# A change to a kernel

A Trainium2 kernel in Tile for eight cores. Each change is traced through the code before it is run; then its result is given, and at the end why.

## The inputs

From the reference program:

~~~python
D_MODEL = 1024
BATCH = 1
SEQ = 256
DEPTH = 2
PLE_DIM = 256
EPS = 1e-6
N_ATTN_HEADS = 8
N_BUCKETS = 32
MAX_DISTANCE = 128
SC_WIDTH = D_MODEL // 2
CONV_WIDTH = 3
SWA_HEADS = N_ATTN_HEADS
SWA_KV_HEADS = 2
SWA_HEAD_DIM = (D_MODEL // 2) // SWA_HEADS
SWA_WINDOW = 128
SWA_BLOCK = 128
SWA_Q_WIDTH = SWA_HEADS * SWA_HEAD_DIM
SWA_KV_WIDTH = SWA_KV_HEADS * SWA_HEAD_DIM
D_IN_EVEN = 3 * SC_WIDTH + SWA_Q_WIDTH + 2 * SWA_KV_WIDTH
MOBA_HEADS = N_ATTN_HEADS
MOBA_HEAD_DIM = D_MODEL // MOBA_HEADS
MOBA_BLOCK = 256
MOBA_TOPK = 3
MOBA_Q_CHUNK = 32
D_FF = ((8 * D_MODEL // 3 + 127) // 128) * 128
N_EXPERTS = 8
TOP_K = 2
D_FF_EXPERT = 7 * D_MODEL // 2
N_EVEN = (DEPTH + 1) // 2
N_ODD = DEPTH // 2
kernel_name = "hybrid_conv_swa_moba_moe_trunk"
_drawn_inputs = setup_float32
def setup_float32(seed: int = 0) -> dict:
    key = jax.random.key(0)
    ks = iter(jax.random.split(key, 40))
    f32 = jnp.float32
    def dense(shape, fan_in):
        return jax.random.normal(next(ks), shape, f32) * (fan_in ** -0.5)
    def gain(shape):
        return 1.0 + 0.05 * jax.random.normal(next(ks), shape, f32)
    return {
        "x": jax.random.normal(next(ks), (BATCH, SEQ, D_MODEL), f32),
        "p": jax.random.normal(next(ks), (DEPTH, BATCH, SEQ, PLE_DIM), f32),
        "rel_bias": 0.5 * jax.random.normal(next(ks), (N_BUCKETS, N_ATTN_HEADS), f32),
        "final_norm": gain((D_MODEL,)),
        "e_norm_mix": gain((N_EVEN, D_MODEL)),
        "e_w_in": dense((N_EVEN, D_MODEL, D_IN_EVEN), D_MODEL),
        "e_conv_w": dense((N_EVEN, CONV_WIDTH, SC_WIDTH), CONV_WIDTH),
        "e_sinks": 0.5 * jax.random.normal(next(ks), (N_EVEN, SWA_HEADS), f32),
        "e_w_out": dense((N_EVEN, SC_WIDTH + SWA_Q_WIDTH, D_MODEL), SC_WIDTH + SWA_Q_WIDTH),
        "e_norm_ffn": gain((N_EVEN, D_MODEL)),
        "e_ffn_gate": dense((N_EVEN, D_MODEL, D_FF), D_MODEL),
        "e_ffn_up": dense((N_EVEN, D_MODEL, D_FF), D_MODEL),
        "e_ffn_down": dense((N_EVEN, D_FF, D_MODEL), D_FF),
        "e_norm_ple": gain((N_EVEN, D_MODEL)),
        "e_ple_gate": dense((N_EVEN, D_MODEL, D_MODEL), D_MODEL),
        "e_ple_proj": dense((N_EVEN, PLE_DIM, D_MODEL), PLE_DIM),
        "o_norm_mix": gain((N_ODD, D_MODEL)),
        "o_w_qkv": dense((N_ODD, D_MODEL, 3 * D_MODEL), D_MODEL),
        "o_w_o": dense((N_ODD, D_MODEL, D_MODEL), D_MODEL),
        "o_norm_ffn": gain((N_ODD, D_MODEL)),
        "o_router": dense((N_ODD, D_MODEL, N_EXPERTS), D_MODEL),
        "o_exp_gate": dense((N_ODD, N_EXPERTS, D_MODEL, D_FF_EXPERT), D_MODEL),
        "o_exp_up": dense((N_ODD, N_EXPERTS, D_MODEL, D_FF_EXPERT), D_MODEL),
        "o_exp_down": dense((N_ODD, N_EXPERTS, D_FF_EXPERT, D_MODEL), D_FF_EXPERT),
        "o_norm_ple": gain((N_ODD, D_MODEL)),
        "o_ple_gate": dense((N_ODD, D_MODEL, D_MODEL), D_MODEL),
        "o_ple_proj": dense((N_ODD, PLE_DIM, D_MODEL), PLE_DIM),
    }
def setup_float32(seed=0):
    import zlib
    import numpy as np
    out = dict(_drawn_inputs(seed))
    spreads = {}
    factors = {'e_sinks': 4.742, 'o_norm_ple': 66.872, 'e_norm_ple': 3.262, 'o_norm_mix': 2.96}
    for name, (base, spread) in spreads.items():
        noise = np.random.default_rng([zlib.crc32(name.encode()), seed]).standard_normal(out[name].shape)
        drawn = base * np.exp(spread * noise) if base else spread * noise
        out[name] = jnp.asarray(drawn.astype(out[name].dtype))
    for name, factor in factors.items():
        out[name] = (out[name] * factor).astype(out[name].dtype)
    return out
def setup_inputs():
    return {k: jnp.asarray(v).astype(jnp.bfloat16) for k, v in setup_float32(0).items()}
~~~

## The kernel

This version passes the check below. Parts that the changes do not touch are left out, as marked.

~~~python
import math
import numpy as np
import concourse.bass as bass
from concourse import mybir
BF = mybir.dt.bfloat16
F32 = mybir.dt.float32
FH = mybir.dt.float16
U32 = mybir.dt.uint32
I32 = mybir.dt.int32
ACTF = mybir.ActivationFunctionType
ALU = mybir.AluOpType
AX = mybir.AxisListType
C8 = ("core_a", "core_b", "hbm")
G8 = [list(range(8))]
NEG = -1.0e30
EPS = 1e-6
def input_shard_spec():
    return {
        "e_ffn_gate": (None, None, C8),
        "e_ffn_up": (None, None, C8),
        "e_ffn_down": (None, C8, None),
        "o_w_o": (None, C8, None),
        "o_exp_gate": (None, C8, None, None),
        "o_exp_up": (None, C8, None, None),
        "o_exp_down": (None, C8, None, None),
    }
def _bucket(d):
    d = np.maximum(d, 0).astype(np.int32)
    me = 16
    sc = np.log(np.maximum(d, me).astype(np.float32) / np.float32(me)) / np.float32(math.log(128 / me))
    large = np.minimum(me + (sc * np.float32(32 - me)).astype(np.int32), 31)
    return np.where(d < me, d, large)
def _consts():
    import ml_dtypes
    x = np.arange(384)
    d = 255 - x
    oh = np.zeros((33, 768))
    for i, hi in enumerate((128, 256)):
        ok = (d >= 0) & (d < hi)
        b = np.where(ok, _bucket(d), 32)
        oh[b, i * 384 + x] = 1.0
    return oh.astype(ml_dtypes.bfloat16)
def kernel(tc, ins, outs):
    nc = tc.nc
    out = outs[0]
    CAP = 96
    oh_d = nc.inline_tensor(_consts(), name="c_oh")
    V, S, T, GP, SY = nc.vector, nc.scalar, nc.tensor, nc.gpsimd, nc.sync
    def allgather(dst, src, pat, **sizes):
        with tc.collective(replica_groups=G8, shared_outs=[dst], sems=1) as cc:
            (r,) = cc.sems
            inc = cc.remote_dma_broadcast_einops(dst, src, remote_sem=r, repeat=pat, sizes=sizes or None)
            cc.wait_inc(r, inc, acquire=[dst])
    def reduce_exchange(dst, src):
        with tc.collective(replica_groups=G8, shared_outs=[dst[:]], sems=1) as cc:
            (r,) = cc.sems
            inc = 0
            for g in range(2):
                inc += cc.remote_dma_broadcast_einops(dst[64 * g:64 * g + 64], src[:, 4 * g:4 * g + 4, :], remote_sem=r, rearrange="R (S p) m f -> S (m p) R f")
            cc.wait_inc(r, inc, acquire=[dst[:]])
    KB8 = 8192
    with tc.manual_schedule(engines={mybir.EngineType.SP, mybir.EngineType.Activation, mybir.EngineType.PE, mybir.EngineType.DVE}), tc.sbuf_pool(name="W", bufs=1) as wpool, tc.sbuf_pool(name="P", bufs=1) as pool, tc.psum_pool(name="PS", bufs=2) as psp:
        _n = [0]
        regions = {"M": [6 * KB8, 99008], "F": [99008, 118272], "E": [118272, 138752], "Q": [138752, 21 * KB8], "G": [0, 3 * KB8]}
        def wtile(shape, dt, off, name):
            _n[0] += 1
            return wpool.tile(shape, dt, name=name + str(_n[0]), offset=off)
        def ra(region, shape, dt=BF, name="e"):
            n = int(np.prod(shape[1:])) * (4 if dt == F32 else 2)
            n = (n + 31) // 32 * 32
            r = regions[region]
            assert r[0] + n <= r[1], (region, name, r, n)
            off = r[0]
            r[0] += n
            return wtile(shape, dt, off, name)
        def sb(shape, dt=BF, name=None, tag=None, bufs=1):
            _n[0] += 1
            nm = (name or "t") + str(_n[0])
            return pool.tile(shape, dt, name=nm, tag=tag or nm, bufs=bufs)
        def wk(name="wk"):
            return sb([128, 256], F32, name=name, tag="wk", bufs=3)
        def tiny(shape, dt=F32, name="ty"):
            return sb(shape, dt, name=name, tag="tiny%d%s" % (int(np.prod(shape[1:])), "h" if dt == FH else ""), bufs=8)
        def xlt(name="xl"):
            return sb([128, 256], FH, name=name, tag="xl", bufs=3)
        def xch(name, dt=FH):
            return sb([128, 8, 256], dt, name=name, tag="xch", bufs=2)
        def snd(name):
            return sb([128, 8, 256], FH, name=name, tag="snd", bufs=1)
        def hnew():
            return sb([128, 256], F32, name="h", tag="h", bufs=2)
        def psA(shape, dt=F32):
            return psp.tile(shape, dt, tag="A", bufs=4, name="psA")
        def psB(shape, dt=F32):
            return psp.tile(shape, dt, tag="B", bufs=1, name="psB")
        def psC(shape, dt=F32):
            return psp.tile(shape, dt, tag="C", bufs=2, name="psC")
        dum = sb([128, 128], name="dum")
        V.memset(dum[:], 0.0)
        dps = psp.tile([128, 512], F32, tag="D", bufs=1, name="psD")
        d0 = dum[:, 0:1]
        def warm(n, w=512):
            for _ in range(n):
                T.matmul(dps[:, 0:w], dum[:], bass.AP(tensor=d0.tensor, offset=d0.offset, ap=[list(d0.ap[0]), [0, w // 128], [1, 128]]), start=True, stop=True)
# ... lines 105 to 108 left out
        iota = pack[:, 512:768]
# ... lines 110 to 117 left out
        GP.iota(iota, pattern=[[1, 256]], base=1, channel_multiplier=0, allow_small_or_imprecise_dtypes=True)
# ... lines 119 to 122 left out
        def rmsL(h, gain, dst, mid=None):
            sq = wk()
            ss = tiny([128, 1])
            V.scalar_tensor_tensor(out=sq[:], in0=h[:], scalar=1.0, in1=h[:], op0=ALU.mult, op1=ALU.mult, accum_out=ss[:])
            ps = psC([128, 1])
            if mid is None:
                warm(3)
            T.matmul(ps[:], gm[:], ss[:], start=True, stop=True)
            if mid is None:
                warm(3)
            hg = wk()
            V.tensor_tensor(out=hg[:, 0:160], in0=h[:, 0:160], in1=gain[:, 0:160], op=ALU.mult)
            V.tensor_tensor(out=hg[:, 160:256], in0=h[:, 160:256], in1=gain[:, 160:256], op=ALU.mult)
            if mid is not None:
                mid()
            rs = tiny([128, 1])
            S.activation(out=rs[:], in_=ps[:], func=ACTF.Ln, bias=epsc[:])
            S.activation(out=rs[:], in_=rs[:], func=ACTF.Exp, scale=-0.5)
            S.activation(out=dst[:, 160:256], in_=hg[:, 160:256], func=ACTF.Copy, scale=rs[:])
            return rs, V.tensor_scalar(out=dst[:, 0:160], in0=hg[:, 0:160], scalar1=rs[:], scalar2=None, op0=ALU.mult)
        def rescale(rs):
            c16 = tiny([128, 1], FH)
            V.tensor_scalar(out=c16[:], in0=rs[:], scalar1=6.2e-5, scalar2=None, op0=ALU.max)
            V.tensor_copy(c32[:], c16[:])
            V.reciprocal(ic[:], c32[:])
            V.tensor_scalar(out=D32[:], in0=id16[:], scalar1=c32[:], scalar2=None, op0=ALU.mult)
            V.tensor_scalar(out=D16[:], in0=id16[:], scalar1=c32[:], scalar2=None, op0=ALU.mult)
        def after(n):
            for _ in range(n):
                i = V.memset(one1[:, 0:1], 1.0)
            return i
        def transL(xn, dst, vec_only=False):
            for s in range(2):
                ps = psC([128, 128], FH)
                T.transpose(ps[:], xn[:, s * 128:(s + 1) * 128], id16[:])
                i = (S.copy if s == 0 and not vec_only else V.tensor_copy)(out=dst[:, s * 128:(s + 1) * 128], in_=ps[:])
            return i
        def sumL(recv, h_old, loads=0):
            ps = psA([128, 256])
            for r in range(8):
                i = T.matmul(ps[:], ident, recv[:, r, :], start=(r == 0), stop=(r == 7))
                if r == 0 and loads:
                    issue(loads, i)
            h = hnew()
            i = V.tensor_tensor(out=h[:], in0=ps[:], in1=h_old[:], op=ALU.add)
            return h, i
        def agview(ag):
            return ag[:].rearrange("p r (s j t u) -> p s j t r u", s=2, j=4, t=2)
        def send_partial(lhs_list, rhs_list, send):
            sv = send[:].rearrange("p (j t) f -> p t j f", t=2)
            n = len(lhs_list)
            regs = [(t, hf, psA([128, 512])) for hf in range(2) for t in (1, 0)]
            for i in range(n - 1):
                for t, hf, ps in regs:
                    T.matmul(ps[:], lhs_list[i](t), rhs_list[i][:, hf * 512:(hf + 1) * 512], start=(i == 0), stop=False)
            for t, hf, ps in regs:
                T.matmul(ps[:], lhs_list[n - 1](t), rhs_list[n - 1][:, hf * 512:(hf + 1) * 512], start=(n == 1), stop=True)
                eng = V.tensor_copy if t == 1 else S.copy
                i_ = eng(out=sv[:, t, 2 * hf:2 * hf + 2, :], in_=ps[:].rearrange("p (j f) -> p j f", j=2))
            return i_
        def att_bias(H, ncol):
            L = []
            for t in (1, 0):
                lo = 128 if t == 0 else 0
                w, nk = ncol - lo, 256 - lo
                ps = psA([128, 260])
                T.matmul(ps[:, 0:w], anti, H[:, lo:ncol], start=True, stop=False)
                L.append((t, w, nk, ps))
            return L
        def att_logits(L, qT, kT):
            for t, w, nk, ps in L:
                T.matmul(ps[:, 0:nk], qT[:, t * 128:(t + 1) * 128], kT[:, 0:nk], start=False, stop=True)
            return L
        def attention(L, vtok, opart, hd, dst, mid=None, late=None):
            PT = sb([128, 3, 128], FH, name="PT", tag="PT")
# ... lines 198 to 231 left out
        def rs_of(h):
            sq = wk()
            ss = tiny([128, 1])
            V.scalar_tensor_tensor(out=sq[:], in0=h[:], scalar=1.0, in1=h[:], op0=ALU.mult, op1=ALU.mult, accum_out=ss[:])
            ps = psC([128, 1])
            T.matmul(ps[:], gm[:], ss[:], start=True, stop=True)
            rs = tiny([128, 1])
            S.activation(out=rs[:], in_=ps[:], func=ACTF.Ln, bias=epsc[:])
            S.activation(out=rs[:], in_=rs[:], func=ACTF.Exp, scale=-0.5, bias=lnh[:])
            return rs
        def hT_start(h, stop=False):
            L = []
            for s in range(2):
                ps = psA([128, 128])
                T.matmul(ps[:], h[:, s * 128:(s + 1) * 128], D32[:], start=True, stop=stop)
                L.append(ps)
            return L
        def hT_add(L, recv):
            for s in range(2):
                for r in range(8):
                    T.matmul(L[s][:], recv[:, r, s * 128:(s + 1) * 128], D16[:], start=False, stop=(r == 7))
        def hT_gain(L, n, dst):
            for s in range(2):
                b = gT[:, 8 * n + s:8 * n + s + 1]
                gv = bass.AP(tensor=b.tensor, offset=b.offset, ap=[list(b.ap[0]), [2, 4], [0, 32]])
                V.tensor_tensor(out=dst[:, s * 128:(s + 1) * 128].rearrange("p (j u) -> p j u", j=4), in0=L[s][:].rearrange("p (j u) -> p j u", j=4), in1=gv, op=ALU.mult)
        def ple(L, n, wgt, pple, h, recv=None):
            if recv is not None:
                hT_add(L, recv)
            rs = rs_of(h)
            S.preload_act_table_set("silu_and_others")
            xT = xlt()
            hT_gain(L, n, xT)
            rc = tiny([128, 1])
            V.tensor_tensor(out=rc[:], in0=rs[:], in1=ic[:], op=ALU.mult)
            ps = psA([128, 256])
            for j in range(4):
                for s in range(2):
                    for jj in range(4):
                        k = 2 * jj + s
                        T.matmul(ps[32 * j:32 * j + 32, :], xT[:, s * 128 + jj * 32:s * 128 + jj * 32 + 32], wgt[:, k, j * 256:(j + 1) * 256],
                                 start=(s == 0 and jj == 0), stop=(s == 1 and jj == 3), tile_position=(0, 32 * j))
            th = wk()
            S.activation(out=th[:], in_=ps[:], func=ACTF.Tanh, scale=rc[:])
            S.preload_act_table_set("natural_log_exp_and_others")
            g1 = wk()
            V.scalar_tensor_tensor(out=g1[:], in0=th[:], scalar=1.0, in1=pple[:], op0=ALU.add, op1=ALU.mult)
            h2 = hnew()
            i = V.tensor_tensor(out=h2[:], in0=g1[:], in1=h[:], op=ALU.add)
            return h2, i
        def gate(dma, on):
            if on is not None:
                tc.add_manual_dep(dma.ins, on.ins.name, mybir.DependencyInfo(mybir.DependencyClass.Sync, mybir.DependencyReason.DATA), reason="pace")
        def pple_load(i, pown, gpid):
            psrc = ins["p"][i, 0].rearrange("(t r u) f -> r t u f", t=2, r=8)
            GP.dma_start(out=pown[:], in_=psrc[bass.ds(gpid, 1)].squeeze(0))
        def pple_of(pown, wproj):
            ps = psC([128, 2, 32], BF)
            for k in range(2):
                T.transpose(ps[:, k, :], pown[:, k * 128:(k + 1) * 128], ident[0:32, 0:32])
            pT = sb([128, 2, 32], name="pT", tag="pT")
            V.tensor_copy(pT[:], ps[:])
            pp = psA([128, 256])
            for j in range(4):
                for k in range(2):
                    T.matmul(pp[32 * j:32 * j + 32, :], pT[:, k, :], wproj[:, k, j * 256:(j + 1) * 256], start=(k == 0), stop=(k == 1), tile_position=(0, 32 * j))
            r = sb([128, 256], F32, name="pple")
            S.activation(out=r[:], in_=pp[:], func=ACTF.Copy, scale=0.5)
            return r
        queue = []
        def issue(n, on=None):
            while n > 0 and queue:
                size, go = queue[0]
                if go.__code__.co_argcount == 0:
                    queue.pop(0)
                    n -= size
                    dma = go()
                else:
                    k = min(size, n, 4)
                    dma = go(size, k)
                    n -= k
                    queue[0] = (size - k, go)
                    if size == k:
                        queue.pop(0)
                gate(dma, on)
                on = None
        def qdma(out_, in_, size=4):
            queue.append((size, lambda: SY.dma_start(out=out_, in_=in_)))
        def qple(tile_, src):
            sv = src.rearrange("(k p) c -> p k c", p=128)
            dv = tile_[:]
            def go(left, k):
                lo = 16 - left
                if lo % 2 or k == 1:
                    c = slice((lo % 2) * 512, (lo % 2) * 512 + 512)
                    d = SY.dma_start(out=dv[:, lo // 2, c], in_=sv[:, lo // 2, c])
                    if k > 1:
                        go(left - 1, k - 1)
                    return d
                n = k // 2
                d = SY.dma_start(out=dv[:, lo // 2:lo // 2 + n, :], in_=sv[:, lo // 2:lo // 2 + n, :])
                if k % 2:
                    go(left - 2 * n, 1)
                return d
            queue.append((16, go))
        def qchunk(lst, c, unit, kind):
            def go(left, k):
                if lst[c] is None:
                    lst[c] = wtile([128, 8, 512], BF, unit * KB8, "w" + kind)
                lo = 8 - left
                if kind == "d":
                    i0 = c * 8 + lo
                    n = min(k, 28 - i0 % 28)
                    src = ins["o_exp_down"][0, 0].rearrange("(b p) d -> p b d", p=128)
                    for o, m in ((0, n), (n, k - n)):
                        if m:
                            h_, b0 = (i0 + o) // 28, (i0 + o) % 28
                            i = SY.dma_start(out=lst[c][:, lo + o:lo + o + m, :], in_=src[:, b0:b0 + m, h_ * 512:h_ * 512 + 512])
                            d = d if o else i
                    return d
                nm = "o_exp_gate" if kind == "g" else "o_exp_up"
                src = ins[nm][0, 0].rearrange("(k p) f -> p k f", p=128)[:, lo:lo + k, c * 512:(c + 1) * 512]
                return SY.dma_start(out=lst[c][:, lo:lo + k, :], in_=src)
            queue.append((8, go))
        send = snd("send")
        if True:
            S.preload_act_table_set("natural_log_exp_and_others")
            x = ra("M", [128, 2, 1024], name="x")
            xr = ins["x"][0].rearrange("(t p) d -> p t d", p=128)
            S.dma_start(out=x[:, 0, :], in_=xr[:, 0, :])
            SY.dma_start(out=x[:, 1, :], in_=xr[:, 1, :])
            gm1 = ra("M", [1, 1024], name="gm1")
            S.dma_start(out=gm1[:], in_=ins["e_norm_mix"][0:1, :])
            oh = ra("M", [33, 768], name="oh")
            S.dma_start(out=oh[:], in_=oh_d[:, :])
            pid = SY.partition_id()
            gpid = GP.partition_id()
            rb = ra("M", [33, 2], name="rb")
            V.memset(rb[:], NEG)
            SY.dma_start(out=rb[0:32, 0:1], in_=ins["rel_bias"][:, bass.ds(pid, 1)])
            gsb = ra("M", [1, 768], name="gsb")
            one1 = sb([1, 128], name="one1")
            V.memset(one1[:], 1.0)
            id16 = sb([128, 128], FH, name="id16")
            V.tensor_copy(id16[:], ident)
            for a in range(4):
                b0 = ident[32 * a:32 * a + 32, 32 * a:32 * a + 1]
                bv = bass.AP(tensor=b0.tensor, offset=b0.offset, ap=[list(b0.ap[0]), [0, 4], [1, 32]])
                V.tensor_scalar(out=gm[32 * a:32 * a + 32, :].rearrange("p (b v) -> p b v", b=4), in0=bv, scalar1=1.0 / 1024, scalar2=None, op0=ALU.mult)
            D32 = sb([128, 128], F32, name="D32")
            D16 = sb([128, 128], FH, name="D16")
# ... lines 383 to 386 left out
            for hh in range(2):
                gp_ = psA([128, 512])
                T.matmul(gp_[:], one1[:], gm1[:, hh * 512:(hh + 1) * 512], start=True, stop=True)
                gps.append(gp_)
            pgs = []
            for i in range(2):
# ... lines 393 to 406 left out
            dcw = ra("M", [64, 3, 64], name="dcw")
            x0 = ra("M", [128, 256], name="x0")
            xsrc = ins["x"][0].rearrange("(t r u) (j f) -> r j t u f", t=2, r=8, j=4)
            for j in range(4):
                GP.dma_start(out=x0[32 * j:32 * j + 32, :], in_=xsrc[bass.ds(gpid, 1), j].squeeze(0))
            g4 = ra("M", [4, 4, 256], name="g4")
            for i, nm in enumerate(("e_norm_ffn", "o_norm_mix", "o_norm_ffn")):
                GP.dma_start(out=g4[:, i, :], in_=ins[nm][0].rearrange("(j f) -> j f", j=4))
            GP.dma_start(out=g4[:, 3, :], in_=ins["final_norm"].rearrange("(j f) -> j f", j=4))
            pown0 = sb([32, 256], name="pown")
            pown1 = sb([32, 256], name="pown")
            pple_load(0, pown0, gpid)
            pple_load(1, pown1, gpid)
            g_ffn0, g_mix1 = ra("Q", [128, 256], name="gain"), ra("Q", [128, 256], name="gain")
            g_ffn1, g_fin = sb([128, 256], name="gain"), sb([128, 256], name="gain")
            g24 = ra("Q", [24, 128], name="g24")
            for i, nm in enumerate(("e_norm_ple", "o_norm_ple", "o_norm_ffn")):
                GP.dma_start(out=g24[8 * i:8 * i + 8, :], in_=ins[nm][0].rearrange("(c p) -> c p", p=128))
            gT = sb([128, 24], F32, name="gT")
            wr32 = sb([128, 8, 8], F32, name="wr32")
            wr = ra("M", [8, 1024], name="wr")
            GP.dma_start(out=wr[:], in_=ins["o_router"][0].rearrange("(c p) e -> c (p e)", c=8))
            wout = ra("M", [128, 1024], name="wout")
            for hf in range(2):
                SY.dma_start(out=wout[64 * hf:64 * hf + 64, :], in_=ins["e_w_out"][0, bass.ds(pid * 64 + 512 * hf, 64), :])
            wfg = ra("F", [128, 8, 352], name="wfg")
            wfu = ra("F", [128, 8, 352], name="wfu")
            SY.dma_start(out=wfg[:], in_=ins["e_ffn_gate"][0].rearrange("(k p) c -> p k c", p=128))
            wfd = ra("F", [128, 3, 1024], name="wfd")
            qdma(wfd[:, 0:2, :], ins["e_ffn_down"][0, 0:256, :].rearrange("(b p) d -> p b d", p=128))
            qdma(wfd[0:96, 2, :], ins["e_ffn_down"][0, 256:352, :], 2)
            wpg = ra("E", [128, 8, 1024], name="wpg")
            wpp = ra("E", [128, 2, 1024], name="wpp")
            qdma(wpp[:], ins["e_ple_proj"][0].rearrange("(k p) c -> p k c", p=128))
            qple(wpg, ins["e_ple_gate"][0])
            wqkv = ra("Q", [128, 8, 3, 128], name="wqkv")
            qsrc = ins["o_w_qkv"][0].rearrange("(k p) c -> p k c", p=128)
            for i in range(3):
                qdma(wqkv[:, :, i, :], qsrc[:, :, bass.ds(i * 1024 + pid * 128, 128)])
            wo = ra("Q", [128, 1024], name="wo")
            qdma(wo[:], ins["o_w_o"][0], 2)
            for c in range(7):
                qchunk(wg, c, 2 * c, "g")
                qchunk(wu, c, 2 * c + 1, "u")
            for c in range(7):
                qchunk(wd, c, 14 + c, "d")
            xT = ra("M", [128, 8, 256], FH, name="xT")
            xn = ra("M", [128, 2, 1024], FH, name="xn")
            rss = []
            for t in range(2):
                ss = tiny([128, 1])
                if t == 0:
                    S.activation(out=xn[:, t, :], in_=x[:, t, :], func=ACTF.Square, accum_out=ss[:])
                else:
                    V.scalar_tensor_tensor(out=xn[:, t, :], in0=x[:, t, :], scalar=1.0, in1=x[:, t, :], op0=ALU.mult, op1=ALU.mult, accum_out=ss[:])
                rs = tiny([128, 1])
                ms = tiny([128, 1])
                S.activation(out=ms[:], in_=ss[:], func=ACTF.Ln, bias=epsc[:], scale=1.0 / 1024)
                S.activation(out=rs[:], in_=ms[:], func=ACTF.Exp, scale=-0.5)
                rss.append(rs)
            warm(1)
            for t in range(2):
# ... lines 469 to 510 left out
            def conv():
                V.tensor_tensor(out=cu[:], in0=zu[0:64, :], in1=cs[:], op=ALU.mult)
                V.tensor_copy(out=vt[:], in_=zv[:])
                yc = psA([64, 256])
                for i in range(3):
                    d = i
                    T.matmul(yc[:, d:256], dcw[:, 2 - i, :], cu[:, 0:256 - d], start=(i == 0), stop=(i == 2))
                return yc
            def conv_out(yc):
                V.tensor_tensor(out=mixT[0:64, :], in0=yc[:], in1=bs[:], op=ALU.mult)
            attention(Lg, vt, 64, 64, mixT, mid=conv, late=conv_out)
            si = send_partial([lambda t: mixT[:, t * 128:(t + 1) * 128]], [wout], send)
            issue(5, si)
            recv = xch("recv")
            reduce_exchange(recv, send)
            gains = (g_ffn0, g_mix1, g_ffn1, g_fin)
            def gain(i):
                ps = psA([128, 256])
                T.matmul(ps[:], sel4[:], g4[:, i, :], start=True, stop=True)
                (S.copy if i % 2 else V.tensor_copy)(out=gains[i][:], in_=ps[:])
            gain(0)
            warm(6)
            h, hi = sumL(recv, x0, 7)
            xl = xlt()
            rs, _ = rmsL(h, g_ffn0, xl)
            xlT = xlt()
            ti = transL(xl, xlT)
            issue(28, after(7))
            rescale(rs)
            gps_ = psC([128, 24], BF)
            T.transpose(gps_[:], g24[:], ident[0:24, 0:24])
            wps = psC([128, 8, 8], BF)
# ... lines 543 to 554 left out
            for b in range(3):
                m = 128 if b < 2 else 96
                ps = (psA if b < 2 else psB)([128, 2, 256])
                for g, w in ((0, wfg), (1, wfu)):
                    for k in range(8):
                        T.matmul(ps[0:m, g, :], w[:, k, b * 128:b * 128 + m], av[:, k % 2, k // 2], start=(k == 0), stop=(k == 7))
                th = wk()
                S.activation(out=th[0:m], in_=ps[0:m, 0, :], func=ACTF.Silu)
                ai = V.tensor_tensor(out=act[0:m, b, :], in0=th[0:m], in1=ps[0:m, 1, :], op=ALU.mult)
            S.preload_act_table_set("natural_log_exp_and_others")
            mk = lambda b, m: (lambda t: act[0:m, b, t * 128:(t + 1) * 128])
            send2 = snd("send2")
            si = send_partial([mk(0, 128), mk(1, 128), mk(2, 96)], [wfd[:, 0, :], wfd[:, 1, :], wfd[0:96, 2, :]], send2)
            issue(5, si)
            warm(7)
            recv2 = xch("recv2")
            reduce_exchange(recv2, send2)
            pple0 = pple_of(pown0, wpp)
            hL = hT_start(h)
            h, hi = sumL(recv2, h, 18)
            h, hi = ple(hL, 0, wpg, pple0, h, recv2)
            xl = xlt()
            rs, _ = rmsL(h, g_mix1, xl)
            xlT = xlt()
            ti = transL(xl, xlT)
            issue(22, after(7))
            rescale(rs)
# ... lines 582 to 604 left out
            def vtrans():
                for t in range(2):
                    T.transpose(pvt[:, t, :], vT[:, t * 128:(t + 1) * 128], id16[:])
                V.tensor_copy(out=vt[:], in_=pvt[:])
# ... lines 609 to 619 left out
        if True:
            xl = xlt()
            pl_ = psC([32, 8])
            def route():
                x32 = wk()
                hT_gain(hL, 2, x32)
                for k in range(8):
                    o = (k % 2) * 128 + (k // 2) * 32
                    T.matmul(pl_[:], x32[:, o:o + 32], wr32[:, k, :], start=(k == 0), stop=(k == 7))
            rs, ni = rmsL(h, g_ffn1, xl, mid=route)
            rc = tiny([128, 1])
            V.tensor_tensor(out=rc[:], in0=rs[:], in1=ic[:], op=ALU.mult)
            xa = xch("xa")
            gc = sb([128, 2], F32, name="gc")
            with tc.collective(replica_groups=G8, shared_outs=[xa[:], gc[:]], sems=2) as cc:
                inc0 = cc.remote_dma_broadcast_einops(xa[:], xl[:], remote_sem=cc.sems[0], repeat="R (m p) f -> S (R p) m f", sizes={"p": 16})
                top = sb([32, 8], F32, name="top")
                V.max(out=top[:], in_=pl_[:])
                gap = tiny([32, 1])
                V.tensor_tensor(out=gap[:], in0=top[:, 1:2], in1=top[:, 0:1], op=ALU.subtract)
                e21 = sb([32, 1], F32, name="e21")
                S.activation(out=e21[:], in_=gap[:], func=ACTF.Exp, scale=rc[0:32])
                idx = sb([32, 8], U32, name="idx")
                V.max_index(out=idx[:], in_max=top[:], in_values=pl_[:])
                idf = sb([32, 2], F32, name="idf")
                V.tensor_scalar(out=idf[:], in0=idx[:, 0:2], scalar1=1.0, scalar2=None, op0=ALU.add)
                den = sb([32, 1], F32, name="den")
                V.tensor_scalar(out=den[:], in0=e21[:], scalar1=1.0, scalar2=None, op0=ALU.add)
                ga = sb([32, 8], F32, name="ga")
                V.tensor_scalar(out=ga[:], in0=iota[0:32, 0:8], scalar1=idf[:, 0:1], scalar2=None, op0=ALU.is_equal)
                gb = sb([32, 8], F32, name="gb")
                V.tensor_scalar(out=gb[:], in0=iota[0:32, 0:8], scalar1=idf[:, 1:2], scalar2=e21[:], op0=ALU.is_equal, op1=ALU.mult)
                gw = sb([32, 1], F32, name="gw")
                V.reciprocal(gw[:], den[:])
                gab = sb([32, 8], F32, name="gab")
                gti = V.tensor_tensor(out=gab[:], in0=ga[:], in1=gb[:], op=ALU.add)
                gt = sb([32, 8], F32, name="gt")
                V.tensor_scalar(out=gt[:], in0=gab[:], scalar1=gw[:], scalar2=None, op0=ALU.mult)
                warm(11)
                issue(1000, gti)
                rescale(rs)
                inc1 = cc.remote_dma_broadcast_einops(gc[:], gt[:], remote_sem=cc.sems[1], rearrange="R (t p) S -> S (R p) t", sizes={"t": 2})
                cc.wait_inc(cc.sems[0], inc0, acquire=[xa[:]])
                cc.wait_inc(cc.sems[1], inc1, acquire=[gc[:]])
            S.preload_act_table_set("silu_and_others")
            maskb = sb([128, 2], name="maskb")
            V.tensor_scalar(out=maskb[:], in0=gc[:], scalar1=0.0, scalar2=None, op0=ALU.is_gt)
            pp = psC([128, 2])
            T.matmul(pp[:], upper, maskb[:], start=True, stop=False)
            T.matmul(pp[:, 1:2], ones, maskb[:, 0:1], start=False, stop=True)
            pcnt = psC([128, 1])
            for t in range(2):
# ... lines 672 to 674 left out
            pos = sb([128, 2], F32, name="pos")
            V.tensor_copy(pos[:], pp[:])
            warm(3)
            xe2 = sb([128, 8, 64], FH, name="xe2")
# ... lines 679 to 694 left out
            def scatter_sel():
                for t in range(2):
                    V.tensor_scalar(out=selg[:, t, :], in0=iota[:, 0:CAP], scalar1=pos[:, t:t + 1], scalar2=gc[:, t:t + 1], op0=ALU.is_equal, op1=ALU.mult)
                pst = psC([128, 2, 128], FH)
                for t in range(2):
                    T.transpose(pst[0:CAP, t, :], selg[:, t, :], id16[:])
                V.tensor_copy(sgT[0:CAP], pst[0:CAP])
            actm = sb([128, 28, CAP], FH, name="actm", tag="actm")
            for b in range(14):
# ... lines 704 to 708 left out
                        for k in range(8):
                            T.matmul(pz[:, i, :], w[f0 // 512][:, k, f0 % 512:f0 % 512 + 128], xe[:, k, :], start=(k == 0), stop=(k == 7))
                th = sb([128, 2, CAP], F32, name="thm", tag="wk", bufs=3)
                S.activation(out=th[:], in_=pg[:], func=ACTF.Silu)
                if b == 3:
                    scatter_sel()
                V.tensor_tensor(out=actm[:, b * 2:b * 2 + 2, :], in0=th[:], in1=pu[:], op=ALU.mult)
            wpp = ra("G", [128, 2, 1024], name="wpp")
            wpg = ra("G", [128, 8, 1024], name="wpg")
            qdma(wpp[:], ins["o_ple_proj"][0].rearrange("(k p) c -> p k c", p=128))
            qple(wpg, ins["o_ple_gate"][0])
            issue(12)
            ysb = ra("G", [128, 1024], FH, name="ysb")
            yT = ra("G", [128, 8, CAP], FH, name="yT")
            send4 = snd("send4")
            recv4 = xch("recv4")
            sv4 = send4[:].rearrange("p (j t) f -> p t j f", t=2)
            def y_turn(g, yps):
                (V.tensor_copy if g else S.copy)(out=yT[:, 4 * g:4 * g + 4, :], in_=yps[:])
            def y_trans(g):
                pty = psC([128, 4, 128], FH)
                for m in range(4):
                    T.transpose(pty[0:CAP, m, :], yT[:, g * 4 + m, :], id16[:])
                pf = pty[0:CAP].rearrange("p m f -> p (m f)")
                o = g * 512
                V.tensor_copy(out=ysb[0:CAP, o:o + 256], in_=pf[:, 0:256])
                S.copy(out=ysb[0:CAP, o + 256:o + 512], in_=pf[:, 256:512])
            def y_scatter(g):
                o = g * 512
                for t in (1, 0):
                    ps = psA([128, 512])
                    T.matmul(ps[:], sgT[0:CAP, t, :], ysb[0:CAP, o:o + 512], start=True, stop=True)
                    i_ = (V.tensor_copy if t == 1 else S.copy)(out=sv4[:, t, 2 * g:2 * g + 2, :], in_=ps[:].rearrange("p (j f) -> p j f", j=2))
                return i_
            with tc.collective(replica_groups=G8, shared_outs=[recv4[:], ovs[:]], sems=2) as cc:
                inc = 0
                incf = cc.remote_dma_broadcast_einops(ovs[:], ovf[:], remote_sem=cc.sems[1], repeat="R p f -> S p (R f)")
                for g in range(2):
                    yps = psA([128, 4, CAP])
                    for b in range(28):
                        if g == 1 and b == 3:
                            y_trans(0)
                        if g == 1 and b == 7:
                            y_scatter(0)
                            inc += cc.remote_dma_broadcast_einops(recv4[0:64], send4[:, 0:4, :], remote_sem=cc.sems[0], rearrange="R (S p) m f -> S (m p) R f")
                        i = g * 28 + b
                        for m in range(4):
                            T.matmul(yps[:, m, :], wd[i // 8][:, i % 8, m * 128:(m + 1) * 128], actm[:, b, :], start=(b == 0 and m == 0), stop=(b == 27 and m == 3))
                    y_turn(g, yps)
                y_trans(1)
                warm(1)
                si = y_scatter(1)
                S.preload_act_table_set("natural_log_exp_and_others")
                issue(100, si)
                inc += cc.remote_dma_broadcast_einops(recv4[64:128], send4[:, 4:8, :], remote_sem=cc.sems[0], rearrange="R (S p) m f -> S (m p) R f")
                cc.wait_inc(cc.sems[0], inc, acquire=[recv4[:]])
                cc.wait_inc(cc.sems[1], incf, acquire=[ovs[:]])
            warm(7)
            pple1 = pple_of(pown1, wpp)
            hL = hT_start(h)
            hm, hi = sumL(recv4, h)
            fin = sb([128, 28 * CAP], BF, name="fin", tag="actm")
            fin = fin[:, 0:2048].rearrange("p (m f) -> p m f", m=8)
            def finish(L, wpg, recv=None):
                h, hi = ple(L, 1, wpg, pple1, hm, recv)
                xl = sb([128, 256], BF, name="xfin", tag="xl", bufs=3)
                rmsL(h, g_fin, xl)
                with tc.collective(replica_groups=G8, shared_outs=[fin], sems=2) as cc:
                    for g in range(2):
                        inc = cc.remote_dma_broadcast_einops(fin[:, 4 * g:4 * g + 4, :], xl[64 * g:64 * g + 64, :], remote_sem=cc.sems[g], repeat="R (m p) f -> S (R p) m f", sizes={"p": 16})
                    for g in range(2):
                        cc.wait_inc(cc.sems[g], inc, acquire=[fin[:, 4 * g:4 * g + 4, :]])
            def spill():
                lost = [None, None, None]
                for i, (nm, c) in enumerate((("o_exp_gate", 0), ("o_exp_up", 0), ("o_exp_gate", 1))):
                    lost[i] = wtile([128, 8, 512], BF, i * KB8, "wl")
                    SY.dma_start(out=lost[i][:], in_=ins[nm][0, 0].rearrange("(k p) f -> p k f", p=128)[:, :, c * 512:(c + 1) * 512])
                lg, lu = [lost[0], lost[2]] + wg[2:], [lost[1]] + wu[1:]
                V.memset(send4[:], 0.0)
                cuts = [(CAP, 64), (CAP + 64, 64), (CAP + 128, 128 - CAP)]
                xs = [xe[:, :, 0:64], xe2[:], xe[:, :, 64:192 - CAP]]
                px = [tiny([128, 2]) for _ in cuts]
                for (o, n), x_, p_ in zip(cuts, xs, px):
                    V.tensor_scalar(out=p_[:], in0=pos[:], scalar1=float(-o), scalar2=None, op0=ALU.add)
                    for t in range(2):
                        V.tensor_scalar(out=sel[:, t, 0:n], in0=iota[:, 0:n], scalar1=p_[:, t:t + 1], scalar2=mask[:, t:t + 1], op0=ALU.is_equal, op1=ALU.mult)
                    for k in range(8):
                        ps = psA([128, 64])
                        for t in range(2):
                            T.matmul(ps[:, 0:n], xa[:, (k // 2) * 2 + t, (k % 2) * 128:(k % 2) * 128 + 128], sel[:, t, 0:n], start=(t == 0), stop=(t == 1))
                        V.tensor_copy(x_[:, k, :], ps[:, 0:n])
                act2 = xch("act2")
                for (o, n), x_, p_ in zip(cuts, xs, px):
                    sgx = sb([128, 3, 128], FH, name="sgx", tag="PT")
                    psx = psC([128, 2, 128], FH)
                    for t in range(2):
                        V.tensor_scalar(out=selg[:, t, 0:n], in0=iota[:, 0:n], scalar1=p_[:, t:t + 1], scalar2=gc[:, t:t + 1], op0=ALU.is_equal, op1=ALU.mult)
                        T.transpose(psx[0:n, t, :], selg[:, t, 0:n], id16[:])
                    V.tensor_copy(sgx[0:n, 0:2, :], psx[0:n])
                    ax = act2[:].rearrange("p a b -> p (a b)")[:, 0:28 * n].rearrange("p (b c) -> p b c", c=n)
                    for f in range(28):
                        pgu = psA([128, 2, 64])
                        for g, w in ((0, lg), (1, lu)):
                            for k in range(8):
                                T.matmul(pgu[:, g, 0:n], w[f // 4][:, k, (f % 4) * 128:(f % 4) * 128 + 128], x_[:, k, :], start=(k == 0), stop=(k == 7))
                        thx = sb([128, 64], F32, name="thx", tag="wk", bufs=3)
                        S.activation(out=thx[:, 0:n], in_=pgu[:, 0, 0:n], func=ACTF.Silu)
                        V.tensor_tensor(out=ax[:, f, :], in0=thx[:, 0:n], in1=pgu[:, 1, 0:n], op=ALU.mult)
                    for g in range(2):
                        ps = psA([128, 512])
                        for b in range(28):
                            i = g * 28 + b
                            T.matmul(ps[0:n, :], ax[:, b, :], wd[i // 8][:, i % 8, :], start=(b == 0), stop=(b == 27))
                        yx = sb([128, 512], FH, name="yx", tag="wk", bufs=3)
                        V.tensor_copy(yx[0:n, :], ps[0:n, :])
                        for t in range(2):
                            ps2 = psA([128, 512])
                            T.matmul(ps2[:], sgx[0:n, t, :], yx[0:n, :], start=True, stop=True)
                            d = sv4[:, t, 2 * g:2 * g + 2, :]
                            V.tensor_tensor(out=d, in0=ps2[:].rearrange("p (j f) -> p j f", j=2), in1=d, op=ALU.add)
                recv5 = xch("recv5")
                reduce_exchange(recv5, send4)
                ps = psA([128, 256])
                for r in range(8):
                    T.matmul(ps[:], ident, recv5[:, r, :], start=(r == 0), stop=(r == 7))
                V.tensor_tensor(out=hm[:], in0=ps[:], in1=hm[:], op=ALU.add)
                wpg2 = wtile([128, 8, 1024], BF, KB8, "wpg")
                SY.dma_start(out=wpg2[:], in_=ins["o_ple_gate"][0].rearrange("(k p) c -> p k c", p=128))
                finish(hT_start(hm, True), wpg2)
            finish(hL, wpg, recv4)
            flag = sb([1, 1], I32, name="flag")
            V.tensor_reduce(out=flag[:], in_=ovs[:], axis=AX.X, op=ALU.max)
            over = nc.values_load(flag[0:1, 0:1], min_val=0, max_val=1)
            with tc.If(over > 0):
                spill()
            ov = out[0].rearrange("(t p) (j f) -> p j t f", t=2, j=4)
            for g in range(2):
                for t in range(2):
                    SY.dma_start(out=ov[:, 2 * g:2 * g + 2, t, :], in_=fin[:, 4 * g:4 * g + 4, :].rearrange("p (j t) f -> p j t f", t=2)[:, :, t, :])
~~~

## The check

Each version is built for the chip and then run in the instruction-level simulator with its race detector on. The run must end, and the outputs must be finite and agree with the reference within bounds. A version can fail by a data race, a semaphore race, a deadlock, NaN or inf, wrong values, a read of memory that it has not written, or a refusal by the build. The simulator fills memory that was never written with NaN and refuses most reads of bytes that still belong to an earlier tile. Tile gives a tile its slot at its first write; tiles of one tag take their slots in the order in which the code first writes them, while other ready work may be reordered; a deadlock over slots is found when the kernel is built. The race detector takes semaphore waits and drains, with what follows from them, as order. Queue order serves between TensorE's matmuls and transposes, except in the row-tile case below; on another engine it does not order a compute instruction's write after an earlier compute instruction's read, whatever the distance. It also counts as data races, when nothing orders them, two engines on one PSUM bank and 32-partition quadrant, reads included; two matmuls from different row tiles of one tiling mode into one bank and quadrant; and two Pool instructions in which different Q7 cores both read or both write the same 16 partitions, the cores being counted from each operand's start partition. A wait on an engine's compute instruction covers its earlier compute instructions. Most reads of SBUF or PSUM bytes last written under another tensor's name are refused, padding included.

## Change 1, to the kernel above

~~~diff
--- before.py
+++ after.py
@@ -255,7 +255,7 @@
                 b = gT[:, 8 * n + s:8 * n + s + 1]
                 gv = bass.AP(tensor=b.tensor, offset=b.offset, ap=[list(b.ap[0]), [2, 4], [0, 32]])
                 V.tensor_tensor(out=dst[:, s * 128:(s + 1) * 128].rearrange("p (j u) -> p j u", j=4), in0=L[s][:].rearrange("p (j u) -> p j u", j=4), in1=gv, op=ALU.mult)
-        def ple(L, n, wgt, pple, h, recv=None):
+        def ple(L, n, wgt, pple, h, recv=None, late=None):
             if recv is not None:
                 hT_add(L, recv)
             rs = rs_of(h)
@@ -271,6 +271,8 @@
                         k = 2 * jj + s
                         T.matmul(ps[32 * j:32 * j + 32, :], xT[:, s * 128 + jj * 32:s * 128 + jj * 32 + 32], wgt[:, k, j * 256:(j + 1) * 256],
                                  start=(s == 0 and jj == 0), stop=(s == 1 and jj == 3), tile_position=(0, 32 * j))
+            if late is not None:
+                pple = late()
             th = wk()
             S.activation(out=th[:], in_=ps[:], func=ACTF.Tanh, scale=rc[:])
             S.preload_act_table_set("natural_log_exp_and_others")
@@ -285,38 +287,42 @@
         def pple_load(i, pown, gpid):
             psrc = ins["p"][i, 0].rearrange("(t r u) f -> r t u f", t=2, r=8)
             GP.dma_start(out=pown[:], in_=psrc[bass.ds(gpid, 1)].squeeze(0))
-        def pple_of(pown, wproj):
+        def pple_t(pown):
             ps = psC([128, 2, 32], BF)
             for k in range(2):
                 T.transpose(ps[:, k, :], pown[:, k * 128:(k + 1) * 128], ident[0:32, 0:32])
             pT = sb([128, 2, 32], name="pT", tag="pT")
-            V.tensor_copy(pT[:], ps[:])
+            V.tensor_scalar(out=pT[:], in0=ps[:], scalar1=0.5, scalar2=None, op0=ALU.mult)
+            return pT
+        def pple_mm(pT, wproj):
             pp = psA([128, 256])
             for j in range(4):
                 for k in range(2):
                     T.matmul(pp[32 * j:32 * j + 32, :], pT[:, k, :], wproj[:, k, j * 256:(j + 1) * 256], start=(k == 0), stop=(k == 1), tile_position=(0, 32 * j))
+            return pp
+        def pple_keep(pp):
             r = sb([128, 256], F32, name="pple")
-            S.activation(out=r[:], in_=pp[:], func=ACTF.Copy, scale=0.5)
+            S.copy(out=r[:], in_=pp[:])
             return r
         queue = []
         def issue(n, on=None):
             while n > 0 and queue:
-                size, go = queue[0]
+                size, go, most = queue[0]
                 if go.__code__.co_argcount == 0:
                     queue.pop(0)
                     n -= size
                     dma = go()
                 else:
-                    k = min(size, n, 4)
+                    k = min(size, n, most)
                     dma = go(size, k)
                     n -= k
-                    queue[0] = (size - k, go)
+                    queue[0] = (size - k, go, most)
                     if size == k:
                         queue.pop(0)
                 gate(dma, on)
                 on = None
         def qdma(out_, in_, size=4):
-            queue.append((size, lambda: SY.dma_start(out=out_, in_=in_)))
+            queue.append((size, lambda: SY.dma_start(out=out_, in_=in_), size))
         def qple(tile_, src):
             sv = src.rearrange("(k p) c -> p k c", p=128)
             dv = tile_[:]
@@ -333,7 +339,7 @@
                 if k % 2:
                     go(left - 2 * n, 1)
                 return d
-            queue.append((16, go))
+            queue.append((16, go, 4))
         def qchunk(lst, c, unit, kind):
             def go(left, k):
                 if lst[c] is None:
@@ -352,7 +358,11 @@
                 nm = "o_exp_gate" if kind == "g" else "o_exp_up"
                 src = ins[nm][0, 0].rearrange("(k p) f -> p k f", p=128)[:, lo:lo + k, c * 512:(c + 1) * 512]
                 return SY.dma_start(out=lst[c][:, lo:lo + k, :], in_=src)
-            queue.append((8, go))
+            if kind == "d" and c == 6:
+                queue.append((4, lambda left, k: go(left + 4, k), 4))
+                queue.append((4, go, 1))
+            else:
+                queue.append((8, go, 4))
         send = snd("send")
         if True:
             S.preload_act_table_set("natural_log_exp_and_others")
@@ -364,6 +374,10 @@
             S.dma_start(out=gm1[:], in_=ins["e_norm_mix"][0:1, :])
             oh = ra("M", [33, 768], name="oh")
             S.dma_start(out=oh[:], in_=oh_d[:, :])
+            wfg = ra("F", [128, 8, 352], name="wfg")
+            wfu = ra("F", [128, 8, 352], name="wfu")
+            fgs = ins["e_ffn_gate"][0].rearrange("(k p) c -> p k c", p=128)
+            SY.dma_start(out=wfg[:, 0:2], in_=fgs[:, 0:2])
             pid = SY.partition_id()
             gpid = GP.partition_id()
             rb = ra("M", [33, 2], name="rb")
@@ -429,9 +443,7 @@
             wout = ra("M", [128, 1024], name="wout")
             for hf in range(2):
                 SY.dma_start(out=wout[64 * hf:64 * hf + 64, :], in_=ins["e_w_out"][0, bass.ds(pid * 64 + 512 * hf, 64), :])
-            wfg = ra("F", [128, 8, 352], name="wfg")
-            wfu = ra("F", [128, 8, 352], name="wfu")
-            SY.dma_start(out=wfg[:], in_=ins["e_ffn_gate"][0].rearrange("(k p) c -> p k c", p=128))
+            SY.dma_start(out=wfg[:, 2:8], in_=fgs[:, 2:8])
             wfd = ra("F", [128, 3, 1024], name="wfd")
             qdma(wfd[:, 0:2, :], ins["e_ffn_down"][0, 0:256, :].rearrange("(b p) d -> p b d", p=128))
             qdma(wfd[0:96, 2, :], ins["e_ffn_down"][0, 256:352, :], 2)
@@ -442,7 +454,8 @@
             wqkv = ra("Q", [128, 8, 3, 128], name="wqkv")
             qsrc = ins["o_w_qkv"][0].rearrange("(k p) c -> p k c", p=128)
             for i in range(3):
-                qdma(wqkv[:, :, i, :], qsrc[:, :, bass.ds(i * 1024 + pid * 128, 128)])
+                for k in range(0, 8, 2):
+                    qdma(wqkv[:, k:k + 2, i, :], qsrc[:, k:k + 2, bass.ds(i * 1024 + pid * 128, 128)], 1)
             wo = ra("Q", [128, 1024], name="wo")
             qdma(wo[:], ins["o_w_o"][0], 2)
             for c in range(7):
@@ -530,7 +543,7 @@
                 (S.copy if i % 2 else V.tensor_copy)(out=gains[i][:], in_=ps[:])
             gain(0)
             warm(6)
-            h, hi = sumL(recv, x0, 7)
+            h, hi = sumL(recv, x0, 9)
             xl = xlt()
             rs, _ = rmsL(h, g_ffn0, xl)
             xlT = xlt()
@@ -569,7 +582,7 @@
             warm(7)
             recv2 = xch("recv2")
             reduce_exchange(recv2, send2)
-            pple0 = pple_of(pown0, wpp)
+            pple0 = pple_keep(pple_mm(pple_t(pown0), wpp))
             hL = hT_start(h)
             h, hi = sumL(recv2, h, 18)
             h, hi = ple(hL, 0, wpg, pple0, h, recv2)
@@ -648,11 +661,11 @@
                 ga = sb([32, 8], F32, name="ga")
                 V.tensor_scalar(out=ga[:], in0=iota[0:32, 0:8], scalar1=idf[:, 0:1], scalar2=None, op0=ALU.is_equal)
                 gb = sb([32, 8], F32, name="gb")
-                V.tensor_scalar(out=gb[:], in0=iota[0:32, 0:8], scalar1=idf[:, 1:2], scalar2=e21[:], op0=ALU.is_equal, op1=ALU.mult)
+                gti = V.tensor_scalar(out=gb[:], in0=iota[0:32, 0:8], scalar1=idf[:, 1:2], scalar2=e21[:], op0=ALU.is_equal, op1=ALU.mult)
                 gw = sb([32, 1], F32, name="gw")
                 V.reciprocal(gw[:], den[:])
                 gab = sb([32, 8], F32, name="gab")
-                gti = V.tensor_tensor(out=gab[:], in0=ga[:], in1=gb[:], op=ALU.add)
+                V.tensor_tensor(out=gab[:], in0=ga[:], in1=gb[:], op=ALU.add)
                 gt = sb([32, 8], F32, name="gt")
                 V.tensor_scalar(out=gt[:], in0=gab[:], scalar1=gw[:], scalar2=None, op0=ALU.mult)
                 warm(11)
@@ -715,8 +728,8 @@
                 V.tensor_tensor(out=actm[:, b * 2:b * 2 + 2, :], in0=th[:], in1=pu[:], op=ALU.mult)
             wpp = ra("G", [128, 2, 1024], name="wpp")
             wpg = ra("G", [128, 8, 1024], name="wpg")
+            qple(wpg, ins["o_ple_gate"][0])
             qdma(wpp[:], ins["o_ple_proj"][0].rearrange("(k p) c -> p k c", p=128))
-            qple(wpg, ins["o_ple_gate"][0])
             issue(12)
             ysb = ra("G", [128, 1024], FH, name="ysb")
             yT = ra("G", [128, 8, CAP], FH, name="yT")
@@ -764,20 +777,28 @@
                 cc.wait_inc(cc.sems[0], inc, acquire=[recv4[:]])
                 cc.wait_inc(cc.sems[1], incf, acquire=[ovs[:]])
             warm(7)
-            pple1 = pple_of(pown1, wpp)
+            pT1 = pple_t(pown1)
             hL = hT_start(h)
             hm, hi = sumL(recv4, h)
             fin = sb([128, 28 * CAP], BF, name="fin", tag="actm")
             fin = fin[:, 0:2048].rearrange("p (m f) -> p m f", m=8)
+            pple1 = []
+            def pple1_mm():
+                pple1.append(pple_mm(pT1, wpp))
+                return pple1[0]
             def finish(L, wpg, recv=None):
-                h, hi = ple(L, 1, wpg, pple1, hm, recv)
+                if pple1:
+                    h, hi = ple(L, 1, wpg, pple1[1], hm, recv)
+                else:
+                    h, hi = ple(L, 1, wpg, None, hm, recv, late=pple1_mm)
+                    pple1.append(pple_keep(pple1[0]))
                 xl = sb([128, 256], BF, name="xfin", tag="xl", bufs=3)
                 rmsL(h, g_fin, xl)
-                with tc.collective(replica_groups=G8, shared_outs=[fin], sems=2) as cc:
-                    for g in range(2):
-                        inc = cc.remote_dma_broadcast_einops(fin[:, 4 * g:4 * g + 4, :], xl[64 * g:64 * g + 64, :], remote_sem=cc.sems[g], repeat="R (m p) f -> S (R p) m f", sizes={"p": 16})
-                    for g in range(2):
-                        cc.wait_inc(cc.sems[g], inc, acquire=[fin[:, 4 * g:4 * g + 4, :]])
+                with tc.collective(replica_groups=G8, shared_outs=[fin], sems=4) as cc:
+                    for g in range(4):
+                        inc = cc.remote_dma_broadcast_einops(fin[:, 2 * g:2 * g + 2, :], xl[32 * g:32 * g + 32, :], remote_sem=cc.sems[g], repeat="R (m p) f -> S (R p) m f", sizes={"p": 16})
+                    for g in range(4):
+                        cc.wait_inc(cc.sems[g], inc, acquire=[fin[:, 2 * g:2 * g + 2, :]])
             def spill():
                 lost = [None, None, None]
                 for i, (nm, c) in enumerate((("o_exp_gate", 0), ("o_exp_up", 0), ("o_exp_gate", 1))):
@@ -842,6 +863,5 @@
             with tc.If(over > 0):
                 spill()
             ov = out[0].rearrange("(t p) (j f) -> p j t f", t=2, j=4)
-            for g in range(2):
-                for t in range(2):
-                    SY.dma_start(out=ov[:, 2 * g:2 * g + 2, t, :], in_=fin[:, 4 * g:4 * g + 4, :].rearrange("p (j t) f -> p j t f", t=2)[:, :, t, :])
+            for g in range(4):
+                SY.dma_start(out=ov[:, g], in_=fin[:, 2 * g:2 * g + 2, :])
~~~

### Trace

1. The hunks, in order.
 - `ple` gains `late`, whose result replaces `pple` after the gate matmuls.
 - `pple_of` splits into `pple_t` (psC, tag "pT", factor 0.5), `pple_mm` (psA) and `pple_keep` (ACT copy to SBUF).
 - Queue entries become triples with `most`. The last down chunk is split into two entries.
 - `wfg`/`wfu` are placed earlier, and the `wfg` load is cut at k=2.
 - `wqkv` is loaded by 12 DMAs of size 1.
 - `sumL(recv, x0, 9)` replaces 7.
 - `gti` becomes the `gb` instruction.
 - The order of `wpg` and `wpp` in the odd layer is swapped.
 - `pple1` becomes a list filled in `finish`.
 - `finish` broadcasts in four pieces with `sems=4`.
 - The output is stored by four DMAs.

2. Is the value of pple unchanged? Before, it was `S.activation(... Copy, scale=0.5)` on the product. Now `pT` holds half of p in bf16, and halving is exact in a binary float. `V.tensor_scalar(out=pT[:], in0=ps[:], scalar1=0.5, ...)` reads one bf16 PSUM operand and writes SBUF, which VectorE may do. `pT` is read by TensorE as before, so the result is the same up to nothing of weight.

3. `late` in `ple`: `pple = late()` returns `pple1[0]`, an fp32 PSUM tile of [128, 256]. The consumer is `V.scalar_tensor_tensor(out=g1[:], in0=th[:], scalar=1.0, in1=pple[:], ...)`. `th` is a wk tile in SBUF, so there is one PSUM input. The Trainium skill's PSUM page says that a second PSUM input would read as zeros, and there is no second. Legal.

4. What does `finish` do on its two calls? First call: `pple1` is empty, so the else branch runs. `pple1_mm` appends pp (index 0), then `pple1.append(pple_keep(pple1[0]))` makes index 1 an SBUF copy. Second call, in `spill`: the list is non-empty, so `pple1[1]` is read. It was written outside the `If`, before it, on every path. No unwritten read there.

5. Do DVE and ACT collide on pp's bank? `g1` reads pp on VectorE. `S.copy(out=r[:], in_=pp[:])` then reads the same bank on ScalarE with no data link between them. The two reads are of one tensor, and Tile's bank tracker orders any pair of two engines on one bank within a tensor, reads included. The printed `y_trans` rests on the same ordering: `V.tensor_copy` and `S.copy` read the two halves of `pf`, one bank. So the copy waits for `g1`; no cycle results, since `g1` needs only `th` and pp, and `th` is earlier on ACT.

6. psA slots in the last phase (4 slots). First writes run hL[0], hL[1], sumL's ps, the gate ps, then pp as the fifth. pp can take sumL's ps slot, whose last reader is the residual add, ahead of `hT_gain` on VectorE. `hT_gain` produces `xT` before the gate matmuls that stand ahead of pp on the PE queue, so that wait is already met. `rs_of` and `rmsL` use psC. The "pT" tag with one buffer: pple0's `pT` was finished in the even layer, and `pT1` is the only later user. The column-tile matmuls of pp are of the form already used, with disjoint quadrants and row tile 0.

7. The `wpp` load is later. Is it written before `pple1_mm` reads it? With the queue emptied by `issue(1000, gti)`, it now holds wpg (16, most 4) and wpp (4). `issue(12)`: go(16,4), go(12,4), go(8,4), blocks 0 to 5. `issue(100, si)`: go(4,4) has lo=12, n=2, blocks 6 and 7; then wpp. Both stand in code before `finish`, so the tile dependency covers the matmul. wpp's bytes 0..4096 in region G are disjoint from wpg, ysb and yT. `spill` overwrites them through `lost[0]` only after the first `finish`.

8. Queue arithmetic from the start. A left-out `issue(14)` comes first and takes wfd (4 + 2), wpp 4 and go(16,4) covering blocks 0 and 1; `issue(5, si)` then takes go(12,4), blocks 2 and 3, and go(8,1), the first half of block 4, leaving 7. With 9: go(7,4): lo=9, second half of block 4, block 5, first half of block 6; go(3,3): second half of block 6, block 7; then 2 of wqkv. `issue(28)`:
 - the other 10 of wqkv.
 - wo 2.
 - 8 rows of wg[0] and 8 rows of wu[0].
 
 All 16 halves are covered once. The 28 are 10 + 2 + 8 + 8.

9. So wqkv and wo are queued in full before the odd layer, as before. Then `issue(5)` takes 5 rows of wg[1]; 18 takes 3 of wg[1], wu[1] and 7 of wg[2]; 22 takes 1 + 8 + 8 + 5, ending in wu[3], unit 7. Does this run into region M? Unit 5 ends at 6·8192 = 49152, where M begins: yes, wg[3] and wu[3] go onto M's bytes, and those loads wait on the tracked accessors of M's tiles. Any `issue` in the left-out lines after the 9 (partly left out: attention) would start two rows later in the list; the attention lines are not guessed at.

10. The split down chunk. `lambda left, k: go(left + 4, k)` with left=4 gives go(8,4): lo=0, rows 48 to 51, n = min(4, 28−20) = 4. The second entry, most 1: go(4,1) lo=4 row 52, then rows 53, 54, 55; n = min(1, 4..1) = 1 each, so `d` is bound at o=0. The lambda's `co_argcount` is 2, so it takes the right branch. Every producer printed now appends a triple.

11. wqkv: k = 0, 2, 4, 6 for each i fill `wqkv[:, k:k+2, i, :]`, the whole tile once. The wfg pieces 0:2 and 2:8 cover k = 0..7. Region F is still claimed in the order wfg, wfu, wfd, so the offsets stand. The early DMA writes from byte 99008, which M never reaches. wfu's load is not in the printed lines and is unchanged by the diff.

12. `gti` is now `gb`, a little earlier on VectorE. Does a weight load rely on the later point? It is only a pacing edge; overwriting M, F, E and Q tiles waits on their tracked accessors. No cycle: `gb` depends on nothing the loads produce.

13. `finish` pieces: xl rows 32g..32g+31 with p=16 give m=2, destination `fin[:, 2g:2g+2, :]` of [128, 2, 256]. Row 32j + 16t + u maps to m = 2j + t, partition 16R + u, as with 64 rows. The four shapes are equal, so one `inc` serves all four waits, each on its own semaphore. A wait cannot be met by another piece's increments.

14. Output: `ov[:, g]` is [p, t, f] for j=g, and `fin[:, 2g:2g+2, :]` is [p, t, f]. Four pieces cover j = 0..3, after all four waits and after the `If`.

15. No fault has been found in the printed lines. The riskiest new access is the ScalarE copy of pp beside VectorE's read of the same PSUM bank; Tile's same-bank ordering within a tensor, on which `y_trans` also rests, closes it. What remains uncertain is the four-semaphore collective and the left-out attention lines. The forecast is that the version passes.

Verdict before the run: it passes the check (chance of passing: 86 in 100).

### Result

The version passed the check.

## Why change 1 passed

A near version deadlocked:

~~~text
concourse.bass_interp.DeadlockException: Deadlock detected!
Tile wl215_2044 (needed by I-2045, InstDMACopy from kernel.py::798) is waiting for a slot of tag 'offset=0 bytes=8192 bufs=1 align_bytes=32' of pool 'W' (bufs=1); live tiles on the bytes of that tag's free slots: wpp192_1616.
If tiles on the same bytes must be live at the same time, give one of them other bytes, for example with offset= or a larger ring window.
Core 0, ins I-2047, InstDMACopy from kernel.py::798 deadlocked waiting for instruction I-2045, InstDMACopy from kernel.py::798 to start in instruction I-2047
[cut]
~~~

From that version to this one:

~~~diff
--- before.py
+++ after.py
@@ -783,6 +783,14 @@
             fin = sb([128, 28 * CAP], BF, name="fin", tag="actm")
             fin = fin[:, 0:2048].rearrange("p (m f) -> p m f", m=8)
+            pple1 = []
+            def pple1_mm():
+                pple1.append(pple_mm(pT1, wpp))
+                return pple1[0]
             def finish(L, wpg, recv=None):
-                h, hi = ple(L, 1, wpg, None, hm, recv, late=lambda: pple_mm(pT1, wpp))
+                if pple1:
+                    h, hi = ple(L, 1, wpg, pple1[1], hm, recv)
+                else:
+                    h, hi = ple(L, 1, wpg, None, hm, recv, late=pple1_mm)
+                    pple1.append(pple_keep(pple1[0]))
                 xl = sb([128, 256], BF, name="xfin", tag="xl", bufs=3)
                 rmsL(h, g_fin, xl)
~~~

The easiest place to break is the second call of `finish`, at the end of `spill`. `wpp` of the odd layer is claimed first in region "G", so its 4096 bytes start at offset 0. `spill` opens with `lost[i] = wtile([128, 8, 512], BF, i * KB8, "wl")`; for i = 0 that is 8192 bytes from offset 0, on top of `wpp`.

In the near version every `finish` passed `late=lambda: pple_mm(pT1, wpp)`. The call in `spill` therefore read `wpp` after `lost[0]` had to be loaded, so `wpp` stayed live past the write that needs its bytes. The message names that pair: `wl215_2044` waits for 'offset=0 bytes=8192', and the live tile is `wpp192_1616`. I-2047 then waits for I-2045 to start.

Here `if pple1:` sends the second call to `pple1[1]`. That is the copy made by `pple1.append(pple_keep(pple1[0]))`, in its own tile of pool "P", outside the `If`. The last read of `wpp` is then in the first `finish`, before `spill`. `wpg` shares region "G" but is replaced by `wpg2` there.

The rule is the message's: tiles on the same bytes must not be live together. The build found the cycle, so the near version gives no program.

On a chip. No chip run of this version is shown, and a pass in the simulator leaves that open.

The trace in hindsight. The forecast was right. Step 4 with step 7 decided it: the second call reads `pple1[1]`, and `lost[0]` overwrites `wpp`'s bytes in region "G" "only after the first `finish`". Neither step says that a second read of `wpp` would be a cycle over slots, and step 15 ranked the PSUM copy as the riskiest access instead, so the reason is reached only in part. The recounts agree: the 16 halves of wpg and rows 48 to 55 are each loaded once. Step 9 set aside the left-out attention lines; the pass settles that doubt and the four-semaphore one for the simulator only.

To carry over. When a matmul is moved into a helper that is called a second time inside an `If`, check whether that arm has already loaded other tiles onto the bytes of the matmul's weights; if so, the second call needs a kept copy of the result, or the weights need bytes that the arm leaves alone, or the arm must load them again into a new tile, as `wpg2` is here.
